# Reordering of write-back DMAs: kept weight pieces, layer-norm saves and gated FFN stores

A Trainium2 kernel in Tile, reviewed for correctness before it was run.

## The reference

~~~python
import math
import jax, jax.numpy as jnp
from jax import lax
import numpy as np
D_MODEL = 1024
BATCH = 1
SEQ = 512
DEPTH = 2
DEC_BATCH = 1
DEC_SEQ = 512
PAST_LEN = 128
N_META = 16
MLA_HEADS = 16
MLA_Q_LORA = 768
MLA_KV_LORA = 256
MLA_D_NOPE = 64
MLA_D_ROPE = 32
MLA_D_V = 64
MLA_SCALE = (MLA_D_NOPE + MLA_D_ROPE) ** -0.5
ROPE_BASE = 10000.0
Q_BLOCK = 128
HG_HEADS = 8
HG_D_K = 128
HG_D_V = D_MODEL // HG_HEADS
HG_HK = HG_HEADS * HG_D_K
HG_HV = HG_HEADS * HG_D_V
HG_CHUNK = 64
D_FF = 2816
CONV_WIDTH = 3
ALPHA = (2 * DEPTH) ** 0.25
BETA = (8 * DEPTH) ** -0.25
EPS = 1e-6
N_MLA_LAYERS = (DEPTH + 1) // 2
N_HGRN_LAYERS = DEPTH // 2
kernel_name = "hybrid_mla_hgrn2_convffn_encoder"
def rms_norm(x, gain):
    x32 = x.astype(jnp.float32)
    y = x32 * lax.rsqrt(jnp.mean(x32 * x32, axis=-1, keepdims=True) + EPS) * gain.astype(jnp.float32)
    return y.astype(x.dtype)
def layer_norm(x, gain, bias):
    x32 = x.astype(jnp.float32)
    mu = jnp.mean(x32, axis=-1, keepdims=True)
    xc = x32 - mu
    var = jnp.mean(xc * xc, axis=-1, keepdims=True)
    y = xc * lax.rsqrt(var + EPS) * gain.astype(jnp.float32) + bias.astype(jnp.float32)
    return y.astype(x.dtype)
def rope_tables(length):
    inv = 1.0 / (ROPE_BASE ** (jnp.arange(0, MLA_D_ROPE, 2, dtype=jnp.float32) / MLA_D_ROPE))
    ang = jnp.arange(length, dtype=jnp.float32)[:, None] * inv[None, :]
    return jnp.cos(ang), jnp.sin(ang)
def apply_rope(x, cos, sin):
    x32 = x.astype(jnp.float32)
    x1, x2 = jnp.split(x32, 2, axis=-1)
    return jnp.concatenate([x1 * cos - x2 * sin, x1 * sin + x2 * cos], axis=-1).astype(x.dtype)
def mla_attend(q_nope, q_rope, k_nope, k_rope, v):
    B, L, H, _ = q_nope.shape
    nb = -(-L // Q_BLOCK)
    pad = nb * Q_BLOCK - L
    def blocks(t):
        t = jnp.pad(t, ((0, 0), (0, pad), (0, 0), (0, 0)))
        return t.reshape(B, nb, Q_BLOCK, H, t.shape[-1]).transpose(1, 0, 2, 3, 4)
    def one_block(args):
        qn, qr = args
        s = jnp.einsum('bqhd,bkhd->bhqk', qn, k_nope) + jnp.einsum('bqhd,bkd->bhqk', qr, k_rope)
        p = jax.nn.softmax(s.astype(jnp.float32) * MLA_SCALE, axis=-1)
        return jnp.einsum('bhqk,bkhd->bqhd', p.astype(v.dtype), v)
    o = lax.map(one_block, (blocks(q_nope), blocks(q_rope)))
    return o.transpose(1, 0, 2, 3, 4).reshape(B, nb * Q_BLOCK, H, MLA_D_V)[:, :L]
def mla_mixer(h, w_in, q_norm, kv_norm, w_uq, w_ukv, w_o, cos, sin):
    B, L, _ = h.shape
    proj = h @ w_in
    c_q, c_kv, k_rope = jnp.split(proj, [MLA_Q_LORA, MLA_Q_LORA + MLA_KV_LORA], axis=-1)
    c_q = rms_norm(c_q, q_norm)
    c_kv = rms_norm(c_kv, kv_norm)
    q = (c_q @ w_uq).reshape(B, L, MLA_HEADS, MLA_D_NOPE + MLA_D_ROPE)
    kv = (c_kv @ w_ukv).reshape(B, L, MLA_HEADS, MLA_D_NOPE + MLA_D_V)
    q_nope, q_rope = jnp.split(q, [MLA_D_NOPE], axis=-1)
    k_nope, v = jnp.split(kv, [MLA_D_NOPE], axis=-1)
    q_rope = apply_rope(q_rope, cos[:, None, :], sin[:, None, :])
    k_rope = apply_rope(k_rope, cos, sin)
    o = mla_attend(q_nope, q_rope, k_nope, k_rope, v)
    return o.reshape(B, L, MLA_HEADS * MLA_D_V) @ w_o
def gla_chunked(q, k, v, logf):
    B, Lp, H, K = q.shape
    V = v.shape[-1]
    C = HG_CHUNK
    N = Lp // C
    ch = lambda t: t.reshape(B, N, C, H, t.shape[-1])
    q, k, v, logf = ch(q), ch(k), ch(v), ch(logf)
    b = jnp.cumsum(logf, axis=2)
    ref = b[:, :, C // 2:C // 2 + 1]
    a = jnp.einsum('bnthk,bnshk->bnhts', q * jnp.exp(b - ref), k * jnp.exp(ref - b))
    a = jnp.where(jnp.tril(jnp.ones((C, C), dtype=bool)), a, 0.0)
    o_intra = jnp.einsum('bnhts,bnshv->bnthv', a, v)
    b_last = b[:, :, -1]
    u = jnp.einsum('bnshk,bnshv->bnhkv', k * jnp.exp(b_last[:, :, None] - b), v)
    q_dec = q * jnp.exp(b)
    def step(s, xs):
        dec_n, u_n, q_n = xs
        o_n = jnp.einsum('bthk,bhkv->bthv', q_n, s)
        return jnp.exp(dec_n)[..., None] * s + u_n, o_n
    s0 = jnp.zeros((B, H, K, V), jnp.float32)
    _, o_inter = lax.scan(step, s0, (b_last.transpose(1, 0, 2, 3), u.transpose(1, 0, 2, 3, 4), q_dec.transpose(1, 0, 2, 3, 4)))
    o = o_intra + o_inter.transpose(1, 0, 2, 3, 4)
    return o.reshape(B, Lp, H, V)
def hgrn2_mixer(h, w_in, lb_param, o_norm, w_o, layer_idx):
    B, L, _ = h.shape
    pad = HG_CHUNK - N_META
    hp = jnp.pad(h, ((0, 0), (pad, 0), (0, 0)))
    Lp = L + pad
    proj = hp @ w_in
    q, i, f_fw, f_bw, g = jnp.split(proj, [HG_HK, HG_HK + HG_HV, 2 * HG_HK + HG_HV, 3 * HG_HK + HG_HV], axis=-1)
    p = jax.nn.softmax(lb_param.astype(jnp.float32), axis=1)
    lb = (jnp.cumsum(p, axis=1) - p[:, :1])[:, layer_idx]
    valid = (jnp.arange(Lp) >= pad)[None, :, None]
    def forget(f_logit, lb_d):
        f = lb_d + (1.0 - lb_d) * jax.nn.sigmoid(f_logit.astype(jnp.float32))
        return jnp.where(valid, f, 1.0)
    heads = lambda t: t.reshape(B, Lp, HG_HEADS, -1).astype(jnp.float32)
    qh, vh = heads(q), heads(i)
    ff = heads(forget(f_fw, lb[0]))
    fb = heads(forget(f_bw, lb[1]))
    rev = lambda t: jnp.flip(t, axis=1)
    o_fw = gla_chunked(qh, 1.0 - ff, vh, jnp.log(ff))
    o_bw = rev(gla_chunked(rev(qh), rev(1.0 - fb), rev(vh), rev(jnp.log(fb))))
    o = (o_fw + o_bw)[:, pad:]
    o = o * lax.rsqrt(jnp.mean(o * o, axis=-1, keepdims=True) + EPS) * o_norm.astype(jnp.float32).reshape(HG_HEADS, HG_D_V)
    o = o.reshape(B, L, HG_HV) * jax.nn.silu(g[:, pad:].astype(jnp.float32))
    return o.astype(h.dtype) @ w_o
def conv_ffn(h, w_up, conv_w, conv_b, w_down):
    L = h.shape[1]
    u = h @ w_up
    half = CONV_WIDTH // 2
    up = jnp.pad(u, ((0, 0), (half, half), (0, 0)))
    u = sum(up[:, j:j + L] * conv_w[j] for j in range(CONV_WIDTH)) + conv_b
    val, gate = jnp.split(u, 2, axis=-1)
    return (jax.nn.silu(gate) * val) @ w_down
def trunk(x, meta_tokens, mla_w_in, mla_q_norm, mla_kv_norm, mla_w_uq, mla_w_ukv, mla_w_o,
          hgrn_w_in, hgrn_lower_bound, hgrn_o_norm, hgrn_w_o,
          ffn_w_up, ffn_conv_w, ffn_conv_b, ffn_w_down, ln_gain, ln_bias):
    B = x.shape[0]
    meta = jnp.broadcast_to(meta_tokens[None].astype(x.dtype), (B, N_META, D_MODEL))
    h = jnp.concatenate([meta, x], axis=1)
    cos, sin = rope_tables(h.shape[1])
    for layer in range(DEPTH):
        j = layer // 2
        if layer % 2 == 0:
            mix = mla_mixer(h, mla_w_in[j], mla_q_norm[j], mla_kv_norm[j], mla_w_uq[j], mla_w_ukv[j], mla_w_o[j], cos, sin)
        else:
            mix = hgrn2_mixer(h, hgrn_w_in[j], hgrn_lower_bound, hgrn_o_norm[j], hgrn_w_o[j], layer)
        h = layer_norm(ALPHA * h + mix, ln_gain[layer, 0], ln_bias[layer, 0])
        h = layer_norm(ALPHA * h + conv_ffn(h, ffn_w_up[layer], ffn_conv_w[layer], ffn_conv_b[layer], ffn_w_down[layer]),
                       ln_gain[layer, 1], ln_bias[layer, 1])
    return h[:, N_META:]
def setup_inputs(seed: int = 0) -> dict:
    key = jax.random.key(seed)
    ks = jax.random.split(key, 24)
    f32 = jnp.float32
    def nrm(k, shape, fan_in, scale=1.0):
        return jax.random.normal(k, shape, f32) * (scale * fan_in ** -0.5)
    def gain(k, shape):
        return 1.0 + 0.02 * jax.random.normal(k, shape, f32)
    NA, NB = N_MLA_LAYERS, N_HGRN_LAYERS
    return {
        "x_prompt": jax.random.normal(ks[0], (BATCH, SEQ, D_MODEL), f32),
        "x_sample": jax.random.normal(ks[1], (DEC_BATCH, DEC_SEQ, D_MODEL), f32),
        "meta_tokens": jax.random.normal(ks[2], (N_META, D_MODEL), f32),
        "mla_w_in": nrm(ks[3], (NA, D_MODEL, MLA_Q_LORA + MLA_KV_LORA + MLA_D_ROPE), D_MODEL),
        "mla_q_norm": gain(ks[4], (NA, MLA_Q_LORA)),
        "mla_kv_norm": gain(ks[5], (NA, MLA_KV_LORA)),
        "mla_w_uq": nrm(ks[6], (NA, MLA_Q_LORA, MLA_HEADS * (MLA_D_NOPE + MLA_D_ROPE)), MLA_Q_LORA),
        "mla_w_ukv": nrm(ks[7], (NA, MLA_KV_LORA, MLA_HEADS * (MLA_D_NOPE + MLA_D_V)), MLA_KV_LORA),
        "mla_w_o": nrm(ks[8], (NA, MLA_HEADS * MLA_D_V, D_MODEL), MLA_HEADS * MLA_D_V, BETA),
        "hgrn_w_in": nrm(ks[9], (NB, D_MODEL, 3 * HG_HK + 2 * HG_HV), D_MODEL),
        "hgrn_lower_bound": 0.1 * jax.random.normal(ks[10], (2, DEPTH, HG_HK), f32),
        "hgrn_o_norm": gain(ks[11], (NB, HG_HV)),
        "hgrn_w_o": nrm(ks[12], (NB, HG_HV, D_MODEL), HG_HV, BETA),
        "ffn_w_up": nrm(ks[13], (DEPTH, D_MODEL, 2 * D_FF), D_MODEL),
        "ffn_conv_w": nrm(ks[14], (DEPTH, CONV_WIDTH, 2 * D_FF), CONV_WIDTH),
        "ffn_conv_b": 0.02 * jax.random.normal(ks[15], (DEPTH, 2 * D_FF), f32),
        "ffn_w_down": nrm(ks[16], (DEPTH, D_FF, D_MODEL), D_FF, BETA),
        "ln_gain": gain(ks[17], (DEPTH, 2, D_MODEL)),
        "ln_bias": 0.02 * jax.random.normal(ks[18], (DEPTH, 2, D_MODEL), f32),
    }
def reference(x_prompt, x_sample, meta_tokens, mla_w_in, mla_q_norm, mla_kv_norm, mla_w_uq, mla_w_ukv, mla_w_o,
              hgrn_w_in, hgrn_lower_bound, hgrn_o_norm, hgrn_w_o,
              ffn_w_up, ffn_conv_w, ffn_conv_b, ffn_w_down, ln_gain, ln_bias):
    y_prompt = trunk(x_prompt, meta_tokens, mla_w_in, mla_q_norm, mla_kv_norm, mla_w_uq, mla_w_ukv, mla_w_o,
                     hgrn_w_in, hgrn_lower_bound, hgrn_o_norm, hgrn_w_o,
                     ffn_w_up, ffn_conv_w, ffn_conv_b, ffn_w_down, ln_gain, ln_bias)
    y_sample = trunk(x_sample, meta_tokens, mla_w_in, mla_q_norm, mla_kv_norm, mla_w_uq, mla_w_ukv, mla_w_o,
                     hgrn_w_in, hgrn_lower_bound, hgrn_o_norm, hgrn_w_o,
                     ffn_w_up, ffn_conv_w, ffn_conv_b, ffn_w_down, ln_gain, ln_bias)
    return (y_prompt, y_sample)
_drawn_inputs = setup_inputs
def setup_inputs(seed=0):
    import zlib
    import numpy as np
    out = dict(_drawn_inputs(seed))
    spreads = {}
    factors = {'meta_tokens': 4.173,
     'mla_q_norm': 8.0,
     'mla_kv_norm': 8.0,
     'hgrn_lower_bound': 3.116,
     'hgrn_o_norm': 8.0,
     'ffn_conv_b': 6.282}
    for name, (base, spread) in spreads.items():
        noise = np.random.default_rng([zlib.crc32(name.encode()), seed]).standard_normal(out[name].shape)
        drawn = base * np.exp(spread * noise) if base else spread * noise
        out[name] = __import__('jax').numpy.asarray(drawn.astype(out[name].dtype))
    for name, factor in factors.items():
        out[name] = (out[name] * factor).astype(out[name].dtype)
    return out
~~~

## The kernel before

This version passed the check below.

Parts that the change does not touch are left out, as marked.

~~~python
import math
from collections import deque
from contextlib import ExitStack
import numpy as np
import concourse.bass as bass
import concourse.tile as tile
from concourse import mybir
from concourse._compat import with_exitstack
F32 = mybir.dt.float32
F32R = mybir.dt.float32r
I32 = mybir.dt.int32
AF = mybir.ActivationFunctionType
ALU = mybir.AluOpType
AX = mybir.AxisListType
PSUM = bass.MemoryType.PSUM
D = 1024
META = 16
T = 528
HT = T // 2
NK = D // 128
DFF = 2816
NJ = DFF // 128
HEADS = 16
HG = 8
QL = 768
KVL = 256
EPS = 1e-6
ALPHA = 4 ** 0.25
SCALE = 96 ** -0.5
NKT = 5
PLAIN = ((0, 0), (1, 0), (7, 0), (0, 1), (7, 1))
SUMS_AT = ((1, 0), (0, 1))
LNW = 4
SKIP = 0
XB = 2
LAZY = False
LATE = ((0, 0),)
ROPE_Q = (64, 32, 96, 0)
SPARE_Q = (96, 0, 64, 32)
NPL = 3
RMSP = 1000
RMSO = ((0, 1, 2, 3, 4, 5, 6, 7), (0, 4, 1, 5, 2, 6, 3, 7))
LAG = 3
N0 = 4
LOAD0 = 9
LOADS = (0, 1, 2, 3, 4, 5, 6, 8)
DEFY = 0
MIXW = 0
ORDER = "0v1fr"
ROW_STEPS = (8, 2)
FILL_STEPS = (0, 1, 2, 5, 7, 9)
MAX_STEPS = {3: (0,), 4: (1,), 5: (2,), 6: (3,), 7: (4, 5, 6), 8: (7, 8), 9: (9,)}
LN_EXP = "natural_log_exp_and_others"
MG = ((0, 1, 2), (3, 4, 5), (6, 7))
P_QN, P_KVN, P_ON, P_LB, P_LN, P_CONV = 0, 6, 8, 16, 48, 112
P_ALL = P_CONV + 2 * 44 * 4
def down_pieces(ms):
    per = 1024 // (128 * len(ms))
    return [range(k, min(k + per, NJ)) for k in range(0, NJ, per)]
def halves(ap):
    return ap.rearrange("p (c t) -> p c t", c=2)
class Weights:
    def __init__(self, tc, pool, plan):
        self.nc = tc.nc
        self.plan = plan
        self.pool = pool
        self.raw, self.ready = deque(), deque()
        self.nd = self.ns = self.pos = 0
        self.sums = self.staging = None
        self.kept = self.last = None
        self.places, self.loaded = {}, set()
        self.shared = kept_places(plan)
    def parts(self):
        self.last = self.pool.tile([128, 2, 1024], F32R, tag="w", name="w", bufs=3)
        return self.last[:, 0], self.last[:, 1]
    @staticmethod
    def columns(key, aps):
        if key[0] == "mix":
            return 512 if key[3] == 3 else 1024
        return math.prod(aps[0].shape) // 128
    def split(self, src, n, engine):
        h, l = self.parts()
        self.nc.scalar.copy(h[:, :n], src)
        engine.tensor_tensor(l[:, :n], src, h[:, :n].bitcast(F32), op=ALU.subtract)
        return h, l
    def split_parts(self, srcs, engine):
        h, l = self.parts()
        for i, src in enumerate(srcs):
            cs = slice(512 * i, 512 * i + 512)
            self.nc.scalar.copy(h[:, cs], src)
            engine.tensor_tensor(l[:, cs], src, h[:, cs].bitcast(F32), op=ALU.subtract)
        return h, l
    def _load(self):
        raws = []
        key, aps = self.plan[self.nd]
        place = piece_place(key)
        for ap in () if place in self.loaded else aps:
            r = self.pool.tile([128, 1024], F32, tag="wraw", name="wraw", bufs=3)
            if len(ap.shape) == 3:
                m, _, c = ap.shape
                dst, ap = r[:, : m * c].rearrange("p (m c) -> p m c", m=m), ap.rearrange("m p c -> p m c")
            else:
                dst = r[:, : ap.shape[-1]]
            self.nc.sync.dma_start(dst, ap)
            raws.append(r)
        self.raw.append(raws)
        if place in self.shared:
            self.loaded.add(place)
        self.nd += 1
    def _split(self):
        key, aps = self.plan[self.ns]
        raws = self.raw.popleft()
        place = piece_place(key)
        if place in self.places:
            parts = self.parts()
            n = self.columns(key, aps)
            self.nc.sync.dma_start(self.last[:, :, :n].bitcast(F32), self.kept[self.places[place]][:, :, :n])
            self.ready.append(parts)
            self.ns += 1
            return
        if key[0] == "mix":
            self.ready.append(self._mix(key, raws))
        else:
            n = math.prod(aps[0].shape) // 128
            on_dve = key[0] in ("rope", "v", "rows") or key[0] == "up" and (key[2] == 0 or key[3] in (0, 1, NJ + 2)) or key[0] == "down" and (self.ns % 2 or key[1:4] in ((1, 1, 2), (1, 1, 3)))
            self.ready.append(self.split(raws[0][:, :n], n, self.nc.vector if on_dve else self.nc.gpsimd))
        if place in self.shared:
            n = self.columns(key, aps)
            self.places[place] = len(self.places)
            self.nc.sync.dma_start(self.kept[self.places[place]][:, :, :n], self.last[:, :, :n].bitcast(F32))
        self.ns += 1
    def _mix(self, key, raws):
        nc = self.nc
        i, place = key[3], key[1] == "h"
        if i == 0:
            self.sums = raws
            return self.split(raws[0], 1024, nc.vector if place else nc.vector)
        if i == 1:
            v, g = self.sums
            a11, a12, a21, a22 = v[:, :512], v[:, 512:], g[:, :512], g[:, 512:]
            s1 = self.staging()[:, :512]
            s2, s3, s4 = (a11, a21, a12) if place else (self.staging()[:, :512] for _ in range(3))
            nc.gpsimd.tensor_tensor(s1, a21, a22, op=ALU.add)
            nc.gpsimd.tensor_tensor(s3, a11, a21, op=ALU.subtract)
            nc.gpsimd.tensor_tensor(s2, s1, a11, op=ALU.subtract)
            nc.gpsimd.tensor_tensor(s4, a12, s2, op=ALU.subtract)
            self.sums = (s2, s1), (s3, s4), (a22,)
        return self.split_parts(self.sums[i - 1], nc.gpsimd if i in ((2,) if place else (2,)) else nc.vector)
    def get(self, key):
        assert self.plan[self.pos][0] == key, (self.plan[self.pos][0], key)
        last = len(self.plan)
        while self.ns < min(self.pos + 2, last):
            while self.nd < min(self.ns + 2, last):
                self._load()
            self._split()
        while self.nd < min(self.ns + 2, last):
            self._load()
        self.pos += 1
        return self.ready.popleft()
def attention_fill(p):
    n = p + 1
    if n == HEADS:
        return []
    s, i = divmod(n, HEADS // 2)
    out = [("pair", s, i)]
    if p % 2 == 0:
        n += 1
        if n < HEADS:
            out.append(("rope", n // 8, n % 8 // 2))
    else:
        out.append(("v", s, i // 2))
    return out
FIRST_FILL = {4: ("rope", 0, 0), 5: ("pair", 0, 0), 8: ("v", 0, 0)}
IN_ORDER = (tuple(range(9)), (8,) + tuple(range(8)))
FIRST_ROWS = ((0,), (1,), (2, 3), (4, 5), (6, 7))
# ... lines 176 to 184 left out
def mixed(h, s):
    return (h, s) not in PLAIN
def piece_place(key):
    kind = key[0]
    if kind == "mix":
# ... lines 190 to 200 left out
    return None
def kept_places(plan):
    places = [piece_place(key) for key, _ in plan]
    return {p for p in places if p and places.count(p) > 1}
def weight_plan(a):
    plan = []
    def add(key, *aps):
        plan.append((key, aps))
    def fill(f):
        kind, s, i = f
# ... lines 211 to 263 left out
    block(1)
    return plan
@with_exitstack
def tile_trunk(ctx: ExitStack, tc: tile.TileContext, a: dict, dbg=None):
# ... lines 268 to 270 left out
    def open_pool(name, bufs=1, **kw):
        cm = tc.tile_pool(name=name, bufs=bufs, reuse_waits="tile", **kw)
# ... lines 273 to 276 left out
    dram = ctx.enter_context(tc.tile_pool(name="dram", bufs=1, space=bass.MemoryType.DRAM))
    o_dr = [dram.tile([NK, 128, T], F32, tag=f"o{i}", name=f"o_dr{i}") for i in range(4)]
    x_dr = [dram.tile([128, NK, T], F32, tag=f"x{i}", name=f"x_dr{i}") for i in range(6)]
    g_dr = [dram.tile([NJ, 128, 2, T], F32, tag=f"g{i}", name=f"g_dr{i}") for i in range(2)]
    acc_dr = dram.tile([NK + 1, 128, T], F32, tag="acc", name="acc_dr")
    const = ctx.enter_context(tc.tile_pool(name="const", bufs=1, side="left"))
    prm = const.tile([128, P_ALL], F32, name="prm")
    ones = const.tile([128, 128], F32, name="ones")
    nc.vector.memset(ones, 1.0)
    eps = const.tile([128, 1], F32, name="eps")
    nc.vector.memset(eps, EPS)
    W = Weights(tc, ctx.enter_context(tc.tile_pool(name="wts", bufs=1, side="left")), weight_plan(a))
    W.kept = dram.tile([len(W.shared), 128, 2, 1024], F32, tag="kept", name="kept_dr")
    def act_pool(s):
        cm, pool = open_pool(f"act{s}", side="right" if s else "left")
        h = pool.tile([128, NK, T], F32R, name=f"ah{s}")
        l = pool.tile([128, NK, T], F32R, name=f"al{s}")
# ... lines 294 to 328 left out
    def split(h, l, src, eh, el):
# ... lines 330 to 333 left out
        el.tensor_tensor(l, src, h.bitcast(F32), op=ALU.subtract)
    def linear(ps, wh, wl, x, ks, w0=0, x0=0, c_range=(0, 1), first=True, last=True):
        xh, xl = x
        for c in c_range:
            cs = slice(c * HT, (c + 1) * HT)
            out = ps[c] if isinstance(ps, list) else ps[:, c, :HT]
            n = len(ks)
            for i, k in enumerate(ks):
                ws = slice(w0 + i * 128, w0 + (i + 1) * 128)
                mm(out, wh[:, ws], xh[:, x0 + k, cs], start=first and i == 0, stop=False)
                mm(out, wh[:, ws], xl[:, x0 + k, cs], start=False, stop=False)
                mm(out, wl[:, ws], xh[:, x0 + k, cs], start=False, stop=last and i == n - 1)
    def colsum(ps, src, t0=0):
        w = (T - t0) // 2
# ... lines 348 to 372 left out
    def mtile():
        return Psum.pool.tile([128, 2, 512], F32, tag="mm", name="mm", bufs=Psum.tiles)
    def bank(tag="mm1", bufs=3):
        return Psum.pool.tile([128, 512], F32, tag=tag, name=tag, bufs=bufs)
# ... lines 377 to 381 left out
    def load_o(layer, s, ks, ring):
        for k in ks:
            r = ring("or")
            nc.sync.dma_start(r, o_dr[2 * layer + s][k])
            split(act[s][0][:, k], act[s][1][:, k], r, nc.scalar, nc.vector if k % 2 else nc.gpsimd)
    def mla():
        keep_cm, keep = open_pool("rope", side="left")
        cosT = keep.tile([128, T], F32, name="cosT")
        sinT = keep.tile([128, T], F32, name="sinT")
        ident = keep.tile([128, 128], F32, name="ident")
        kr = [keep.tile([128, T], F32, name=f"kr{s}") for s in range(2)]
        rqh, rql = (keep.tile([128, T], F32R, name=f"rq{n}") for n in "hl")
        qh, ql = ([keep.tile([128, T], F32R, name=f"{n}{j}") for j in range(4)] for n in ("qh", "ql"))
        kh, kl = ([keep.tile([128, T + 64], F32R, name=f"{n}{j}") for j in range(4)] for n in ("kh", "kl"))
        vh = [keep.tile([128, NKT - 1, 192], F32R, name=f"vh{j}") for j in range(3)]
        vl = [keep.tile([128, NKT - 1, 192], F32R, name=f"vl{j}") for j in range(3)]
        vz = [keep.tile([80, 192], F32R, name=f"vz{j}") for j in range(3)]
        def copies(t, rows, c0=16):
            return t[rows, T:].rearrange("p (a b) -> p a b", b=32)[:, :, c0 : c0 + 16]
        def split_keys(j, rows, src, eh, el):
            last = src[:, 1, HT - 16 :].unsqueeze(1).to_broadcast([rows.stop - rows.start, 2, 16])
            for h, l, x in ((halves(kh[j][rows, :T]), halves(kl[j][rows, :T]), src), (copies(kh[j], rows), copies(kl[j], rows), last)):
                (eh.copy if eh is nc.scalar else eh.tensor_copy)(h, x)
                el.tensor_tensor(l, x, h.bitcast(F32), op=ALU.subtract)
# ... lines 406 to 414 left out
        def load_x(s, ks):
            for k in ks:
                r = ip.tile([128, T], F32, tag="xr", name="xr", bufs=2)
# ... lines 418 to 420 left out
        def rms(s, raws, ss):
            rr = []
            for i, n in enumerate((QL, KVL)):
                ps = psum_pair()
                colsum(ps, ss[i])
                r = ip.tile([128, T], F32, tag=f"r{i}", name="r")
                t = ip.tile([128, T], F32, tag="sq", name="rt", bufs=2)
# ... lines 428 to 439 left out
        def pieces(f):
# ... lines 441 to 453 left out
            elif kind == "pair":
                ja = 2 * (i % 2)
                for which, n, x0 in (("q", 6, 0), ("k", 2, 6)):
# ... lines 457 to 469 left out
                    if which == "q":
                        for j in (ja, ja + 1):
                            rows = slice(ROPE_Q[j], ROPE_Q[j] + 32)
                            spare = slice(SPARE_Q[j], SPARE_Q[j] + 1)
                            nc.sync.dma_start(qh[j][spare].bitcast(F32), ql[j][spare].bitcast(F32))
                            nc.sync.dma_start(qh[j][rows].bitcast(F32), rqh[rows].bitcast(F32))
                            nc.sync.dma_start(ql[j][rows].bitcast(F32), rql[rows].bitcast(F32))
                            if i < 2:
                                split_keys(j, rows, halves(kr[s][rows]), nc.vector, nc.gpsimd)
# ... lines 479 to 508 left out
        def score_max(u, i):
            j = u % 4
            if i == 0:
                mx[u] = keep.tile([128, NKT], F32, tag="mx", name="mx", bufs=2)
# ... lines 513 to 518 left out
            if i == NKT - 1:
                d = keep.tile([128, T], F32R, tag="dg", name="dg")
                m = mx.pop(u)
                nc.gpsimd.tensor_tensor(
                    d[:, : T - n].rearrange("p (a b) -> p a b", b=128),
# ... lines 524 to 529 left out
        def max_row(u):
            j = u % 4
            d = dg.pop(u)
            ps = mtile()
            for c in range(2):
# ... lines 535 to 537 left out
        def first_tiles(s):
            load_x(0, range(NK))
            tiles = [mtile() for _ in range(4)]
            for ks in FIRST_ROWS:
                w = W.get(("rows", ks[0]))
                for k in ks:
                    for m, ps in enumerate(tiles):
                        w0 = (m * len(ks) + k - ks[0]) * 128
                        linear(ps, *w, act[s], (k,), w0=w0, c_range=range(2), first=k == 0, last=k == NK - 1)
            return tiles
        def fill_slots():
# ... lines 549 to 572 left out
        for s in range(2):
            raws, ss = [None] * 8, []
            for i, m in enumerate(IN_ORDER[s]):
# ... lines 576 to 592 left out
                else:
                    raw = ip.tile([128, T], F32, tag="craw", name="craw", bufs=8)
                    raws[m] = raw
                    evac = nc.vector.tensor_copy(halves(raw), ps[:, :, :HT]).ins
                    if m in (0, 6):
                        ss.append(ip.tile([128, T], F32, tag="ss", name="ss", bufs=2))
                        nc.scalar.activation(halves(ss[-1]), ps[:, :, :HT], AF.Square)
                    else:
                        sq = ip.tile([128, T], F32, tag="sq", name="sq", bufs=2)
# ... lines 602 to 620 left out
        def ring(tag):
            rows, bufs, dt = rings[tag]
            return ap.tile([rows, T], dt, tag=tag, name=tag, bufs=bufs)
        probs, outs, pairs = {}, {}, {}
        def scores(u, i):
            j = u % 4
            last = i == NKT - 1
            n = 80 if last else 128
            ks = slice(i * 128, i * 128 + n)
            ps = mtile()
# ... lines 631 to 637 left out
            ph = ring("ph")
            if last:
                lo = slice(32, 48)
                nc.scalar.copy(ph[:n], p[:n])
# ... lines 642 to 647 left out
        def values(u, i):
            s, h = divmod(u, HEADS)
            e = h % 2
            if i == 0:
                outs[u] = Psum.pool.tile([128, 2, 512], F32, tag="pv", name="pv", bufs=1)
            o = outs[u]
            slot = (u // 2) % 3
            ph, pl = probs.pop((u, i))
            vs = slice(64 * e, 64 * e + 128)
            low, rows = (slice(0, 64), slice(0, 64)) if e == 0 else (vs, slice(0, 128))
# ... lines 658 to 665 left out
            if i == NKT - 1:
# ... lines 667 to 671 left out
                nc.vector.tensor_copy(halves(op[rows]), o[rows, :, :HT])
                outs.pop(u)
                if e == 1:
                    lookup(rc, rc, AF.Exp, scale=-1.0)
                    nc.gpsimd.tensor_tensor(op, op, rc, op=ALU.mult)
                    nc.sync.dma_start(o_dr[s][h // 2], op)
                    pairs.pop(u // 2)
        pend = deque()
        for p in range(HEADS):
# ... lines 681 to 689 left out
            for step in range(10):
# ... lines 691 to 694 left out
                pend.append((u, i))
                ns = MAX_STEPS.get(step, ()) if p < HEADS - 1 else ()
                for what in ORDER:
                    if what == "v" and len(pend) > LAG:
# ... lines 699 to 701 left out
                    if what in "01":
                        for n in ns[:1] if what == "0" else ns[1:]:
                            score_max(nxt + n // NKT, n % NKT)
                    if what == "r" and p < HEADS - 1 and step == ROW_STEPS[0]:
# ... lines 706 to 718 left out
    def hgrn(e_cm):
        NC, SC = 8, 4
# ... lines 721 to 725 left out
        xm = f1.tile([128, NK, 128], F32R, name="xm")
        W.staging = lambda: f1.tile([128, 512], F32, tag="s1", name="s1", bufs=1)
        def part(tag):
            return f1.tile([128, HT], F32, tag=tag, name=tag)
        def meta_cols():
            raw = staged()[:, : 2 * NK * META].rearrange("p (s k t) -> p s k t", s=2, k=NK)
            nc.vector.memset(xm.bitcast(F32), 0.0)
            for s in range(2):
                nc.sync.dma_start(raw[:, s], x_dr[2 + s][:, :, :META])
                h, l = (xm[:, :, c : c + META] for c in (32 * s, 64 + 32 * s))
                split(h, l, raw[:, s], nc.scalar, nc.vector)
        def sums(s):
            return [t.rearrange("p k (c t) -> p (k c) t", c=2) for t in act[1 - s]]
        def token_sums(s):
            th, tl = sums(s)
            for k in range(4):
                y1, y2 = staged("y1"), staged("y2")
                nc.sync.dma_start(y1, x_dr[2 + s][:, k])
                nc.sync.dma_start(y2, x_dr[2 + s][:, 4 + k])
                b11, b12, b21, b22 = y1[:, :HT], y1[:, HT:], y2[:, :HT], y2[:, HT:]
                nc.vector.tensor_tensor(b11, b12, b11, op=ALU.subtract)
# ... lines 747 to 753 left out
        def staged(name="xr"):
            return f1.tile([128, T], F32, tag="xr", name=name, bufs=XB)
        def load_x1():
            for k in range(NK):
                r = staged()
                nc.sync.dma_start(r, x_dr[3][:, k])
                split(act[1][0][:, k], act[1][1][:, k], r, nc.scalar, nc.vector if k % 2 else nc.gpsimd)
        def values(hp, s):
            ws = [W.get(("v", hp, s, p)) for p in range(2)]
            v = vt[hp, s] = f1.tile([128, SC, 256], F32, tag="v", name="v", bufs=2)
# ... lines 764 to 777 left out
        def meta_values(hp, s, ws):
# ... lines 779 to 784 left out
            for q in range(2):
                vm = f1.tile([META, 256], F32, tag=f"vm{q}", name="vm", bufs=4 if q else 2)
# ... lines 787 to 791 left out
        def project(h, s):
            z = [f1.tile([128, T], F32, tag=f"z{i}", name=f"z{i}", bufs=2) for i in range(4)]
# ... lines 794 to 852 left out
        def gates(h, s):
            z = zs.pop((h, s))
            gg = wk.tile([128, T], F32, tag="gg", name="gg", bufs=2)
            b, ke, qe, kd, qd, qo = ([None, None] for _ in range(6))
            def tl(tag, d, shape=(128, T), bufs=1):
                return wk.tile(list(shape), F32, tag=f"{tag}{d}", name=f"{tag}{d}", bufs=bufs)
# ... lines 859 to 865 left out
            head, tail, dc = (wk.tile([128, 18], F32, tag=n, name=n) for n in ("head", "tail", "dc"))
# ... lines 867 to 902 left out
            def small(name, n, bufs=1):
                return wk.tile([128, n], F32, tag=name, name=name, bufs=bufs)
# ... lines 905 to 924 left out
        def core(h, s):
            ke, qe, kd, qd, qo, dt, gg = ops.pop((h, s))
            v, vm = vt[h // 2, s], vms[h // 2, s]
            hc = slice(128 * (h % 2), 128 * (h % 2) + 128)
            tk = lambda c: slice(META + 128 * c, META + 128 * (c + 1))
            ob = Psum.pool.tile([128, 2, 512], F32, tag="o", name="o", bufs=1)
            om, um = ob[:, 1, :META], ob[:, 1, 128:256]
            kT = []
            for d in range(2):
                pt = bank("a", 3)
                t = wk.tile([128, SC, 128], F32, tag=f"kT{d}", name=f"kT{d}")
                cs = range(3) if d == 0 else range(SC)
                for c in cs:
                    nc.tensor.transpose(pt[:, c * 128 : c * 128 + 128], ke[d][:, tk(c)], ident)
                if d == 0:
                    nc.tensor.transpose(pt[:META, 384:512], ke[d][:, :META], ident)
                n = len(cs) * 128
                nc.scalar.copy(t.rearrange("p c t -> p (c t)")[:, :n], pt[:, :n])
                if d == 0:
# ... lines 944 to 970 left out
            at = wk.tile([128, SC, 128], F32, tag="at", name="at")
            nc.vector.tensor_tensor(at, am[0], am[1], op=ALU.add)
            atm = wk.tile([META, META], F32, tag="atm", name="atm")
            nc.gpsimd.tensor_tensor(atm, amm[0], amm[1], op=ALU.add)
            sf = wk.tile([128, SC, 128], F32, tag="sf", name="sf")
            sb = wk.tile([128, SC, 128], F32, tag="sb", name="sb")
# ... lines 977 to 1003 left out
            sq = wk.tile([128, T], F32, tag="sq", name="sq")
# ... lines 1005 to 1010 left out
            r = wk.tile([128, T], F32, tag="r", name="r")
            t = wk.tile([128, T], F32, tag="m", name="rt")
# ... lines 1013 to 1018 left out
            if s == 0 or h < HG - 2:
                nc.sync.dma_start(o_dr[2 + s][h], ot)
            else:
                split(act[s][0][:, h], act[s][1][:, h], ot, nc.scalar, nc.vector)
        def project_out():
            t = [f1.tile([128, T], F32, tag=f"z{i}", name=f"w{i}", bufs=2) for i in range(4)]
            for m in range(NK):
                xr, acc = t[m % 2], t[2 + m % 2]
                nc.sync.dma_start(xr, x_dr[2][:, m])
                wh, wl = W.get(("wo", 1, 0, m))
                for c in range(2):
# ... lines 1030 to 1036 left out
                if m == 0:
                    s1 = f1.tile([128, T], F32, tag="z3", name="ws", bufs=2)
                    nc.gpsimd.tensor_copy(s1, acc)
                else:
                    nc.vector.tensor_tensor(s1, s1, acc, op=ALU.add)
                nc.sync.dma_start(acc_dr[m], acc)
                yield
            nc.sync.dma_start(acc_dr[NK], s1)
        gens = []
        def step():
# ... lines 1047 to 1055 left out
        lb = f1.tile([128, 2, NK], F32, name="lb")
        c1 = f1.tile([128, 2, NK], F32, name="c1")
        pr = f1.tile([128, 2, 2, NK], F32, name="pr")
# ... lines 1059 to 1079 left out
        ident = keep.tile([128, 128], F32, name="hident")
        nc.gpsimd.dma_start(ident, a["ident"])
        tri = keep.tile([128, 2, 128], I32, name="tri")
        nc.gpsimd.dma_start(tri, a["tri"])
        ends = keep.tile([128, T + 1], F32, name="ends")
# ... lines 1085 to 1088 left out
        am = [keep.tile([128, SC, 128], F32, name=f"am{d}") for d in range(2)]
        amm = [keep.tile([META, META], F32, name=f"amm{d}") for d in range(2)]
# ... lines 1091 to 1128 left out
    def mean(s1, n, tp, t0=0):
# ... lines 1130 to 1132 left out
        mu = tp.tile([128, T], F32, tag="mu", name="mu", bufs=mean_tiles(tp))
# ... lines 1134 to 1136 left out
    def shift(acc, s1, tp, t0=0):
        mu = mean(s1, 128 * len(acc), tp, t0)
        q = tp.tile([128, T], F32, tag="s2", name="q", bufs=1)
# ... lines 1140 to 1143 left out
    def add_square(q, x, first, tp, t0=0):
        sq = q if first else tp.tile([128, T], F32, tag="t", name="sq")
# ... lines 1146 to 1148 left out
    def layer_norm(s, acc, s1, tp, layer, which, dest, save=None, q=None):
        base = P_LN + (layer * 2 + which) * 16
        t0 = META if dest == "out" else 0
        mu, less = mean(s1, D, tp, t0), None
        if q is None:
            ss = [tp.tile([128, T], F32, tag="s1", name="ss", bufs=2), None]
            for k in range(NK):
# ... lines 1156 to 1159 left out
                elif k == 1:
                    sq = ss[1] = tp.tile([128, T], F32, tag="s2", name="s2", bufs=1)
                else:
                    sq = tp.tile([128, T], F32, tag="t", name="sq")
# ... lines 1164 to 1168 left out
            nc.vector.tensor_tensor(q[:, t0:], q[:, t0:], s2[:, t0:], op=ALU.add)
            yield 2 if dest == "mix" else LNW
        else:
            less = tp.tile([128, T], F32, tag="t", name="less")
# ... lines 1173 to 1175 left out
        r = tp.tile([128, T], F32, tag="mu", name="r", bufs=mean_tiles(tp))
        t = tp.tile([128, T], F32, tag="t", name="rt")
        rstd(ps, D, q, r, t, t0, less)
        if less is not None:
            for k in range(NK):
                e = nc.vector if k in (1, 4, 6) else nc.gpsimd
                e.tensor_tensor(acc[k][:, t0:], acc[k][:, t0:], mu[:, t0:], op=ALU.subtract)
        xh, xl = act[s]
        for k in range(NK):
            y = acc[k]
            nc.vector.scalar_tensor_tensor(
                y[:, t0:], y[:, t0:], prm[:, base + k : base + k + 1], r[:, t0:], op0=ALU.mult, op1=ALU.mult
            )
            nc.scalar.activation(y[:, t0:], y[:, t0:], AF.Identity, bias=prm[:, base + 8 + k : base + 9 + k])
            if dest == "out":
                nc.sync.dma_start(a["y"][s, :, k], y[:, t0:])
                continue
            if dest == "mix" or s == 0:
                split(xh[:, k], xl[:, k], y, nc.scalar, nc.gpsimd if k % 2 else nc.vector)
            nc.sync.dma_start(save[:, k], y)
        yield
    def mixes(y1, y2, k, tmix, tp):
        th, tl = tmix
        b11, b12, b21, b22 = y1[:, :HT], y1[:, HT:], y2[:, :HT], y2[:, HT:]
        m = tp.tile([128, T], F32, tag="t", name="t12")
        m3 = tp.tile([128, T], F32, tag="t", name="t3")
        nc.vector.tensor_tensor(m[:, :HT], b12, b11, op=ALU.subtract)
        nc.vector.tensor_tensor(m[:, HT:], b22, m[:, :HT], op=ALU.subtract)
        nc.gpsimd.tensor_tensor(m3[:, :HT], b22, b12, op=ALU.subtract)
        split(th[:, k, :2], tl[:, k, :2], halves(m), nc.scalar, nc.vector)
        split(th[:, k, 2], tl[:, k, 2], m3[:, :HT], nc.scalar, nc.gpsimd if k % 2 else nc.vector)
    def last_mix(s, tmix, tp):
        th, tl = tmix
        xh, xl = act[s]
        for k in range(4):
            m = tp.tile([128, T], F32, tag="t", name="t4")
            nc.vector.tensor_tensor(m[:, :HT], xh[:, 4 + k, :HT].bitcast(F32), th[:, k, 1].bitcast(F32), op=ALU.subtract)
# ... lines 1213 to 1220 left out
    def mlp_block(layer, dest):
# ... lines 1222 to 1224 left out
        def mix_tiles(s):
            cm, pool = open_pool(f"mix{layer}{s}", side="right")
            return cm, [pool.tile([128, 4, 3, HT], F32R, name=f"t{n}{s}") for n in "hl"]
        started = {}
        def outputs(layer, s, m):
# ... lines 1230 to 1234 left out
            if m == 0:
                for i in range(2):
                    started[i] = mtile(), W.get(("wo", layer, s, i))
                    ps, w = started[i]
                    linear(ps, *w, act[s], range(NK - 1), last=False)
            ps, w = started.pop(m)
            linear(ps, *w, act[s], range(NK - 1, NK), w0=(NK - 1) * 128, first=False)
            return ps
# ... lines 1243 to 1245 left out
        W.staging = lambda: stp.tile([128, T], F32, tag="gr", name="gr", bufs=4)
# ... lines 1247 to 1249 left out
        for s in range(2):
            acc = []
            s1 = cp.tile([128, T], F32, tag="s1", name="s1", bufs=2)
            given = layer == 1 and s == 0
            q, n0 = None, N0 if s == 0 else NK
            if given:
                nc.sync.dma_start(s1, acc_dr[NK])
            for m in range(NK):
                if given:
                    acc.append(acc_pool.tile([128, T], F32, tag=f"acc{m}", name=f"acc{m}", bufs=1))
                    nc.sync.dma_start(acc[m], acc_dr[m])
                    continue
                xr = cp.tile([128, T], F32, tag="xr", name="xr", bufs=3)
                nc.sync.dma_start(xr, src(s, m))
                ps = outputs(layer, s, m)
                if m == n0:
                    mu, q = shift(acc, s1, cp)
                    s1 = cp.tile([128, T], F32, tag="s1", name="s1", bufs=2)
                acc.append((cp if s else acc_pool).tile([128, T], F32, tag=f"acc{m}", name=f"acc{m}", bufs=1))
# ... lines 1269 to 1298 left out
        for s in range(2):
            for j in range(NPL):
                cs = []
                pair = []
                for m in (j, NJ + j) if s == 1 and j == 0 else ():
                    pair.append((mtile(), *W.get(("up", layer, s, m))))
                for k in range(NK) if pair else ():
                    for ps, wh, wl in pair:
                        linear(ps, wh, wl, act[s], (k,), w0=128 * k, c_range=range(2), first=k == 0, last=k == NK - 1)
                for m in (j, NJ + j):
                    if pair:
                        ps = pair[m // NJ][0]
                    else:
                        wh, wl = W.get(("up", layer, s, m))
                        ps = mtile()
                        linear(ps, wh, wl, act[s], range(NK))
                    u = cp.tile([128, T + 2], F32, tag="u", name="u", bufs=2)
                    nc.gpsimd.memset(u[:, 0 : T + 2 : T + 1], 0.0)
                    nc.scalar.copy(halves(u[:, 1 : T + 1]), ps[:, :, :HT])
                    c = cp.tile([128, T], F32, tag="xr", name="c", bufs=3)
                    conv(c, u, m)
                    cs.append(c)
                    tick()
                lookup(cs[1], cs[1], AF.Silu)
                nc.gpsimd.tensor_tensor(cs[0], cs[0], cs[1], op=ALU.mult)
                nc.sync.dma_start(g_dr[layer][j, :, s], cs[0])
            if s == 0:
                drain()
                if f"h{layer}" in dbg:
                    for q in range(2):
                        nc.sync.dma_start(dbg[f"h{layer}"][q], act[q][0].bitcast(F32))
            last_mix(s, tmix[s], cp)
        close(c_cm)
        d_cm, dp = open_pool(f"d{layer}", side="left")
        def gated():
            return [dp.tile([128, 2, T], F32, tag=f"c{half}", name="c", bufs=2 - half) for half in range(2)]
        first = gated()
        us = [dp.tile([128, 2, T + 2], F32, name=f"u{i}") for i in range(2)]
        for u in us:
            nc.gpsimd.memset(u[:, :, 0 : T + 2 : T + 1], 0.0)
        def product(w, w0, block):
            wh, wl = w
            ps = mtile()
# ... lines 1342 to 1356 left out
        def part(tag):
            return dp.tile([128, 2, HT], F32, tag=tag, name=tag)
        for j in range(NPL, NJ):
# ... lines 1360 to 1381 left out
            nc.vector.tensor_tensor(ug[:, :, lo], u3, p4, op=ALU.add)
            cs = first if j == NPL else gated()
            for half in range(2):
                conv(cs[half], us[half], j + half * NJ)
            lookup(cs[1], cs[1], AF.Silu)
            nc.vector.tensor_tensor(cs[0], cs[0], cs[1], op=ALU.mult)
            nc.sync.dma_start(g_dr[layer][j], cs[0])
        close(d_cm, mix_cm[1], mix_cm[0], act_cm[1])
        g2_cm, g2 = open_pool(f"g2{layer}", side="right")
        g1_cm, g1 = open_pool(f"g1{layer}", side="right")
        e_cm, ep = open_pool(f"e{layer}", bufs=3, side="left")
        out = x_dr[2:4]
        t0 = META if dest == "out" else 0
        wd = (T - t0) // 2
        gs = {}
        def load_g(s, k):
            r = W.staging()
            nc.sync.dma_start(r[:, t0:], g_dr[layer][k, :, s, t0:])
            gp = g1 if k < NJ - NK else g2
            h = gp.tile([128, T], F32R, tag=f"gh{k}", name=f"gh{k}")
            l = gp.tile([128, T], F32R, tag=f"gl{k}", name=f"gl{k}")
            split(h[:, t0:], l[:, t0:], r[:, t0:], nc.scalar, nc.gpsimd if k % 2 else nc.vector)
            gs[s, k] = h, l
        def last_group(acc, s1):
# ... lines 1406 to 1410 left out
            for m in ms:
                xr.append(ep.tile([128, T], F32, tag="xr", name="xr", bufs=2))
                nc.sync.dma_start(xr[-1][:, t0:], mid[1][:, m, t0:])
            qs = []
            def shift_first():
# ... lines 1416 to 1422 left out
            def finish(c, ps):
# ... lines 1424 to 1453 left out
                for k in range(NK):
# ... lines 1455 to 1457 left out
                    odd = nc.scalar if c and k > 3 else nc.gpsimd
                    (odd if k % 2 else nc.sync).dma_start(a["y"][1, :, k, c * wd : (c + 1) * wd], y)
                yield
            n = len(ms) * 128
            starts = {ks[0] for ks in down_pieces(ms)}
            later(shift_first(), 1)
            for m in ms:
                acc[m] = ep.tile([128, T], F32, tag="acc", name="acc", bufs=9)
# ... lines 1466 to 1482 left out
        for s in range(2):
            acc = [None] * NK
            s1 = ep.tile([128, T], F32, tag="s1", name="s1", bufs=2)
            for g, ms in enumerate(MG):
                if g == 2 and s == 1 and dest == "out":
                    last_group(acc, s1)
                    close(g1_cm, g2_cm)
# ... lines 1490 to 1493 left out
                for k in range(NJ):
# ... lines 1495 to 1500 left out
                    for i in range(len(ms)):
                        ws = slice((k - k0) * n + i * 128, (k - k0) * n + i * 128 + 128)
                        for c in range(2):
                            cs = slice(t0 + c * wd, t0 + (c + 1) * wd)
                            o = pss[i][:, c, :wd]
                            mm(o, wh[:, ws], gh[:, cs], start=k == 0, stop=False)
                            mm(o, wh[:, ws], gl[:, cs], start=False, stop=False)
                            mm(o, wl[:, ws], gh[:, cs], start=False, stop=k == NJ - 1)
                    if k % 2:
                        tick()
                for i, m in enumerate(ms):
                    xr = ep.tile([128, T], F32, tag="xr", name="xr", bufs=2)
                    nc.sync.dma_start(xr[:, t0:], mid[s][:, m, t0:])
                    acc[m] = ep.tile([128, T], F32, tag="acc", name="acc", bufs=9)
                    nc.vector.scalar_tensor_tensor(
# ... lines 1516 to 1518 left out
            if s == 1:
                drain()
                close(g1_cm, g2_cm)
                act_cm[1], act[1] = act_pool(1)
            later(layer_norm(s, acc, s1, ep, layer, 1, dest, out[s]), 1)
        return e_cm, st_cm
    mla()
    cm = mlp_block(0, "hgrn")
    if "stop" in dbg:
        drain()
        for q in range(2):
            nc.sync.dma_start(dbg["h2"][q], act[q][0].bitcast(F32))
        close(*cm, Psum.cm, act_cm[1], act_cm[0])
        return
# ... lines 1533 to 1541 left out
def _host_inputs(i):
# ... lines 1543 to 1578 left out
    out["rope"] = np.stack([np.tile(np.concatenate([cos, cos], 0), (4, 1)), np.tile(np.concatenate([-sin, sin], 0), (4, 1))]).astype(np.float32)
# ... lines 1580 to 1583 left out
def kernel(**inputs):
# ... lines 1585 to 1588 left out
    args = {n: nc.dram_tensor(n, v.shape, mybir.dt.from_np(v.dtype), kind="ExternalInput").ap() for n, v in arrays.items()}
    args["y"] = nc.dram_tensor("y", (2, 128, NK, T - META), F32, kind="ExternalOutput").ap()
# ... lines 1591 to 1596 left out
~~~

## The change

The change takes stores that nobody needs at once out of the way of the loads on the sync DMA queue. The write-back of a split weight piece that will be used again now goes out when the piece is handed to its consumer, not right after the split; a pending write-back is flushed early if the same piece must be reloaded first. The layer-norm saves to DRAM are grouped after the loop that normalises and splits all eight blocks. The gated FFN products of the plain columns leave from the GpSimd queue, the engine that computes them.

~~~diff
--- before.py
+++ after.py
@@ -67,8 +67,9 @@
         self.raw, self.ready = deque(), deque()
         self.nd = self.ns = self.pos = 0
         self.sums = self.staging = None
         self.kept = self.last = None
+        self.stores = {}
         self.places, self.loaded = {}, set()
         self.shared = kept_places(plan)
     def parts(self):
         self.last = self.pool.tile([128, 2, 1024], F32R, tag="w", name="w", bufs=3)
@@ -111,8 +112,10 @@
         key, aps = self.plan[self.ns]
         raws = self.raw.popleft()
         place = piece_place(key)
         if place in self.places:
+            for pos in [p for p in self.stores if piece_place(self.plan[p][0]) == place]:
+                self.nc.sync.dma_start(*self.stores.pop(pos))
             parts = self.parts()
             n = self.columns(key, aps)
             self.nc.sync.dma_start(self.last[:, :, :n].bitcast(F32), self.kept[self.places[place]][:, :, :n])
             self.ready.append(parts)
@@ -126,9 +129,9 @@
             self.ready.append(self.split(raws[0][:, :n], n, self.nc.vector if on_dve else self.nc.gpsimd))
         if place in self.shared:
             n = self.columns(key, aps)
             self.places[place] = len(self.places)
-            self.nc.sync.dma_start(self.kept[self.places[place]][:, :, :n], self.last[:, :, :n].bitcast(F32))
+            self.stores[self.ns] = self.kept[self.places[place]][:, :, :n], self.last[:, :, :n].bitcast(F32)
         self.ns += 1
     def _mix(self, key, raws):
         nc = self.nc
         i, place = key[3], key[1] == "h"
@@ -154,8 +157,10 @@
                 self._load()
             self._split()
         while self.nd < min(self.ns + 2, last):
             self._load()
+        if self.pos in self.stores:
+            self.nc.sync.dma_start(*self.stores.pop(self.pos))
         self.pos += 1
         return self.ready.popleft()
 def attention_fill(p):
     n = p + 1
@@ -1191,9 +1196,10 @@
                 nc.sync.dma_start(a["y"][s, :, k], y[:, t0:])
                 continue
             if dest == "mix" or s == 0:
                 split(xh[:, k], xl[:, k], y, nc.scalar, nc.gpsimd if k % 2 else nc.vector)
-            nc.sync.dma_start(save[:, k], y)
+        for k in range(NK) if dest != "out" else ():
+            nc.sync.dma_start(save[:, k], acc[k])
         yield
     def mixes(y1, y2, k, tmix, tp):
         th, tl = tmix
         b11, b12, b21, b22 = y1[:, :HT], y1[:, HT:], y2[:, :HT], y2[:, HT:]
@@ -1320,9 +1326,9 @@
                     cs.append(c)
                     tick()
                 lookup(cs[1], cs[1], AF.Silu)
                 nc.gpsimd.tensor_tensor(cs[0], cs[0], cs[1], op=ALU.mult)
-                nc.sync.dma_start(g_dr[layer][j, :, s], cs[0])
+                nc.gpsimd.dma_start(g_dr[layer][j, :, s], cs[0])
             if s == 0:
                 drain()
                 if f"h{layer}" in dbg:
                     for q in range(2):
~~~

## The check

The check is the build for the chip, then a run in the instruction-level simulator with its race detector on. The run must end, and the outputs must be finite and agree with the reference within bounds. The ways it can end:

A. it passes
B. a data race: two accesses to the same memory (SBUF, PSUM or DRAM) that nothing orders, a PSUM bank conflict among them
C. a semaphore race: a wait that different increments can meet, or an increment or clear that is not ordered with a wait and can change what the wait sees
D. deadlock or hang: instructions wait on each other for ever, whether the build finds the cycle, the simulator stops, or the run times out
E. NaN or inf turns up in an output or on the way
F. wrong values: finite, but they differ from the reference by more than the check allows
G. a read of memory that was never written or still holds another tile's data, or an access out of bounds
H. the build refuses the kernel: no space, an operand or instruction that the hardware rules do not allow, or a check of the builder such as low-precision accumulation
I. the chip stops the program with an error

## The review, before the run

**Deferred kept stores against the `w` slots (bufs=3).** This is the riskiest part.
- In `get` at position p, `while self.ns < min(self.pos + 2, last)` has split pieces up to p+1. The store of p is issued next, then `self.pos += 1`.
- The tile of p is written in get(p-1), or in get(0) for the first piece. The tiles of p+1, p+2 and p+3 are written in get(p), get(p+1) and get(p+2).
- The fourth tile, which can take p's slot, is therefore first written two calls after p's store was traced. The store is an accessor that the release of p waits for. The fourth tile is not written before it, so no slot cycle exists.

**Which tile the store reads.** The tuple is built at split time from `self.last`. `split` and `split_parts` each call `parts()` once, so `self.last` is the tile just written. A later rebinding of `self.last` does not change the stored access pattern. Callers use the parts as matmul operands, so the store and the matmuls are two reads.

**Read of `kept` before its store.**
- A second use at q > p is split in get(q-1), before that call issues its own store.
- If q ≥ p+2, the store of p went out in get(p), an earlier call.
- If q = p+1, the store is still pending. The new loop over `self.stores` issues it before `parts()` and before the reload. The later `if self.pos in self.stores` then finds nothing, so there is no double store.
- The list comprehension is built before any `pop`, so the dictionary is not changed while being iterated.
- Store and load use the same `columns(key, aps)`, hence the same n. In both cases store precedes load in code order on one DRAM tile, so a completion wait is generated. The Trainium skill's DMA page says that sharing a queue would not be enough and that the completion semaphore is what orders two DMAs.

**Stores left over.** Every plan entry passes through `get`, which asserts the key, so every entry of `stores` is popped.

**Sync queue order.** A reload of p+1 can now stand before the store of p. It waits for the matmuls of an earlier piece, likely p-2, which do not need that store. The raw loads for p+3 wait for the split of p, not for its store. No circle.

**Layer-norm saves.**
- The second loop runs in the same generator step as the first; no `yield` lies between them. No traced code from outside this step can come between an activation into `y` and its save.
- `acc` is the list bound at the call; the down phase of s=1 makes a new one with `acc = [None] * NK`.
- The `acc` tag has 9 buffers. Eight belong to s=0, so the second tile of s=1 waits for a save. That save is traced in the same step as before, so the condition is unchanged.
- For `dest != "out"`, t0 is 0 and whole tiles are valid. For `"out"` the iterable is `()`, so `save` is not touched.
- For `"hgrn"` with s=1 the split is skipped and the save still happens, as before.

**Gated stores on GpSimd.**
- `cs[0]` is produced by `nc.gpsimd.tensor_tensor(cs[0], cs[0], cs[1], op=ALU.mult)`. The DMA follows it and waits for its completion, so the Pool queue does not wait on later work.
- Both sides are F32 [128, 528] with 2112-byte rows: no cast, no transpose, no PSUM operand. Some of the final output stores already use this queue.
- `xr` has 3 buffers. Reuse of the slot waits for this DMA's completion, and so does memory reused after `close(c_cm)`.
- The reader is `load_g` on sync, from `g_dr[layer][k, :, s, t0:]`. It overlaps the written slice, so the tracked dependency becomes a wait across queues. Slices for different j and s are disjoint.
- There are 3 stores per s and layer, 12 in all, of 128 rows each: little descriptor load.

**Numerics and space.** No arithmetic, tile shape, pool or PSUM bank changes.

The place that deserves the least trust is the deferred store when a reload is adjacent; the flush covers it. Next is the `xr` memory handed to the next pool while a GpSimd DMA may still read it, which rests on the release tracking.

A 90%, B 3%, C 1%, D 3%, E 0.5%, F 0.5%, G 1%, H 0.7%, I 0.3%.

Forecast: A.

## The result

The version passed the check. It also gave the right result on a Trainium2 chip.

## An earlier try

An earlier version of this change produced NaN or inf:

~~~text
NonfiniteError: kept_dr_81 has 262144 nan elements, 100%
~~~

From that version to this one:

~~~diff
--- before.py
+++ after.py
@@ -107,18 +107,20 @@
         self.raw.append(raws)
         if place in self.shared:
             self.loaded.add(place)
         self.nd += 1
     def _split(self):
         key, aps = self.plan[self.ns]
         raws = self.raw.popleft()
         place = piece_place(key)
         if place in self.places:
+            for pos in [p for p in self.stores if piece_place(self.plan[p][0]) == place]:
+                self.nc.sync.dma_start(*self.stores.pop(pos))
             parts = self.parts()
             n = self.columns(key, aps)
             self.nc.sync.dma_start(self.last[:, :, :n].bitcast(F32), self.kept[self.places[place]][:, :, :n])
             self.ready.append(parts)
             self.ns += 1
             return
         if key[0] == "mix":
             self.ready.append(self._mix(key, raws))
         else:
~~~

## Which parts matter

Each of these was run through the same check:

- the change without its part at lines 115 to 115 (from `parts = self.parts()`) of the kernel before: produced NaN or inf ("NonfiniteError: kept_dr_81 has 262144 nan elements, 100%")
- the change without its part at lines 1195 to 1195 (from `nc.sync.dma_start(save[:, k], y)`) of the kernel before: passed the check
- the change without its part at lines 1324 to 1324 (from `nc.sync.dma_start(g_dr[layer][j, :, s], cs[0])`) of the kernel before: passed the check

## Why

The risk that decided an earlier try is the reload of a kept piece before its store.

In `get` at position p, the loop `while self.ns < min(self.pos + 2, last)` splits pieces up to p+1. Only afterwards does `if self.pos in self.stores` issue the store of p. A second use at p+2 or later is split in get(p+1) or later, after that store. A second use at p+1 is split inside get(p), before it.

The earlier try lacked the flush. So did the run without the part at line 115. Both stopped with "kept_dr_81 has 262144 nan elements, 100%". That count is 128 × 2 × 1024, one full entry of `W.kept`, so a reload read an entry that no store had filled. By the index count above, this needs two consecutive plan positions with the same place.

Dependency tracking follows the order in which instructions are written. With the load written first it only holds the later store back, and the load reads never-written DRAM, which the simulator fills with NaN.

The flush closes this. It pops each pending store of the same place and issues it before the load, so the load depends on the store through the `kept` tile. The pop also keeps `get` from storing again. Placing the same loop after the load's `dma_start` would bring the fault back (not run).

**Slots of tag `w`, bufs=3.** The tile of p+3 can take p's slot and is first written in get(p+2). The store of p is written at the latest in get(p), so it stands before the reuse and the slot waits for it. Holding the store of p back to the end of get(p+2) would put it behind the reuse (not run).

**What the store reads.** The tuple takes `self.last[:, :, :n]` at split time, after a single `parts()` call. A later rebinding of `self.last` does not change it. Building the tuple from `self.last` when `get` issues the store would save the wrong piece, because p+1 is already split by then (not run).

**Layer-norm saves.** `save[:, k]` now takes `acc[k]`, the same tile as `y`, in a second loop with no `yield` between the two. A `yield` there would let other code be written between the activation and the save (not run).

**Gated stores.** `nc.gpsimd.dma_start(g_dr[layer][j, :, s], cs[0])` follows the GpSimd product that writes `cs[0]`. The reader `load_g` reads an overlapping slice of the same DRAM tile, so the wait crosses queues. No cast or transpose is involved.

The runs without the save change and without the gated-store change also passed. Neither of these two parts is needed to pass the check, and neither repairs the other.

The evidence does not say which plan keys are adjacent, since most of `weight_plan` is left out. It does not show whether any part saves time.

## On a chip

A simulator pass does not show that every order of DMA completion on a chip is safe; here a run on a Trainium2 chip also gave the right result, which covers the timings of that run only. The Trainium skill's page "DMA: Bandwidth & Descriptors" says that two DMAs on one queue are not ordered write to read, so the reload of `kept` rests on the completion wait that its tracked dependency produces. What the chip would return for a never-written `kept` entry is not shown.

## The review in hindsight

The forecast was right, and the step that decided it is under "Read of `kept` before its store". The review split the case into q ≥ p+2 and q = p+1, found the store still pending in the second, and saw that "The new loop over `self.stores` issues it before `parts()` and before the reload."

That is the part whose absence gave NaN both in the earlier try and in the run with the part left out. The review also named the adjacent reload as the place deserving the least trust.

It treated the adjacency as a possibility only. The plan's lines are left out, so the code shown could not settle it; the run without the flush shows that an early reload does happen. The layer-norm and GpSimd-store parts, which it closed by the single generator step and by the tracked `g_dr` dependency, passed with or without the change.

## What to carry to other kernels

When a store is deferred in a pipeline that prefetches, find the smallest distance between a piece's first and second use and compare it with the prefetch depth; here, without the flush, a prefetch of one piece ahead overtook a store that waited for its consumer. Dependency tracking orders accesses as they are written, so a load written before its store is not held back and reads what the memory held before that store. Flush pending stores of the same place before the reload, and let the flush remove the entry so that it is not stored twice. Check also that the reload waits for the completion of the flushed store, since issue order on one queue does not give that, and that the held-back store is still written before its source slot is reused.
